# A change to a kernel

A Trainium2 kernel in Tile. Each change is traced through the code before it is run; then its result is given, and at the end why.

## The inputs

From the reference program:

~~~python
D_MODEL = 1024
BATCH = 1
SEQ = 1024
DEPTH = 1
D_MIX = D_MODEL
HG_HEADS = 4
HG_DK = 128
HG_DV = 128
HG_WIDTH = HG_HEADS * HG_DV
HG_CHUNK = 64
SG_GROUPS = 4
SG_CH = 128
SG_WIDTH = SG_GROUPS * SG_CH
SG_CHUNK = 128
IN_COLS = 3 * HG_HEADS * HG_DK + HG_WIDTH + 2 * SG_WIDTH
SPLIT_POINTS = (HG_HEADS * HG_DK, 2 * HG_HEADS * HG_DK, 2 * HG_HEADS * HG_DK + HG_WIDTH,
                2 * HG_HEADS * HG_DK + 2 * HG_WIDTH)
MOE_GROUPS = 4
MOE_EXPERTS_PER_GROUP = 8
MOE_EXPERTS = MOE_GROUPS * MOE_EXPERTS_PER_GROUP
MOE_TOP_K = 2
MOE_HIDDEN = 512
MOE_BLOCK = 128
ALPHA = (2.0 * DEPTH) ** 0.25
BETA = (8.0 * DEPTH) ** -0.25
LN_EPS = 1e-5
RMS_EPS = 1e-6
kernel_name = "hymba_hgrn2_gmlp_hiermoe_deepnorm_adaln"
_first_inputs = setup_inputs
_narrow_inputs = setup_inputs
~~~

The reference program's inputs, by name, type and shape:

~~~text
x: float32 [1, 1024, 1024]
c: float32 [1, 1024]
w_ada: float32 [1, 1024, 6144]
b_ada: float32 [1, 6144]
w_in: float32 [1, 1024, 3072]
lb_logits: float32 [2, 512]
hg_norm_w: float32 [1, 128]
sg_ln_g: float32 [1, 512]
sg_ln_b: float32 [1, 512]
sg_w: float32 [1, 4, 128, 128]
sg_b: float32 [1, 4, 128]
w_out: float32 [1, 1024, 1024]
ln1_g: float32 [1, 1024]
ln1_b: float32 [1, 1024]
router_group_w: float32 [1, 1024, 4]
router_group_b: float32 [1, 4]
router_expert_w: float32 [1, 4, 1024, 8]
router_expert_b: float32 [1, 4, 8]
w_up: float32 [1, 32, 1024, 1024]
w_down: float32 [1, 32, 512, 1024]
ln2_g: float32 [1, 1024]
ln2_b: float32 [1, 1024]
~~~

## The kernel

This version passes the check below. Parts that the changes do not touch are left out, as marked.

~~~python
from collections import deque
from contextlib import ExitStack
import concourse.bass as bass
import concourse.tile as tile
from concourse import mybir
from concourse.bass import ds
from concourse._compat import with_exitstack
F32 = mybir.dt.float32
F32R = mybir.dt.float32r
BF16 = mybir.dt.bfloat16
I32 = mybir.dt.int32
U32 = mybir.dt.uint32
U8 = mybir.dt.uint8
AF = mybir.ActivationFunctionType
OP = mybir.AluOpType
AX = mybir.AxisListType
PSUM = bass.MemoryType.PSUM
ALPHA = 2.0 ** 0.25
LN_EPS = 1e-5
RMS_EPS = 1e-6
P = 128
T = 1024
D = 1024
# ... lines 24 to 55 stand in the diff
MX = (2, 0, 0, 2)
MG = 1
M0 = 2
G1 = 5
G2 = 7
W8 = 0
WM = 0
# ... lines 63 to 73 left out
COLS = [slice(0, 512), slice(512, 1024)]
@with_exitstack
def tile_hybrid_moe_layer(
    ctx: ExitStack, tc: tile.TileContext,
    x: bass.AP, c: bass.AP, w_ada: bass.AP, b_ada: bass.AP, w_in: bass.AP, lb_logits: bass.AP,
    hg_norm_w: bass.AP, sg_ln_g: bass.AP, sg_ln_b: bass.AP, sg_w: bass.AP, sg_b: bass.AP,
    w_out: bass.AP, ln1_g: bass.AP, ln1_b: bass.AP, rg_w: bass.AP, rg_b: bass.AP,
    re_w: bass.AP, re_b: bass.AP, w_up: bass.AP, w_down: bass.AP, ln2_g: bass.AP, ln2_b: bass.AP,
    out: bass.AP,
):
    nc = tc.nc
    V, S, G, PE = nc.vector, nc.scalar, nc.gpsimd, nc.tensor
    dram = ctx.enter_context(tc.tile_pool(name="dram", bufs=1, space=bass.MemoryType.DRAM))
# ... lines 87 to 96 left out
    ps = start.enter_context(tc.tile_pool(name="ps0", bufs=1, space=PSUM, reuse_waits="tile"))
    ctx.enter_context(tc.manual_schedule())
    pools = [(ps, 2)]
# ... lines 100 to 107 left out
    def row_bcast(ap, n):
        return bass.AP(tensor=ap.tensor, offset=ap.offset, ap=[[0, P], [1, n]])
    def load(dst, src):
        nc.sync.dma_start(dst, src)
    QP, Fg, TL, Vv_ = (p1.tile([P, 2048], F32, name=n) for n in ("QP", "Fg", "TL", "Vv"))
    vec = [p1.tile([P, 1024], F32, name=f"vec{i}") for i in range(5)]
    wct, sgc = (wsg[:, sl].rearrange("p (h t) -> p h t", h=NH) for sl in (slice(0, 512), slice(512, 1024)))
    g2p = cst([P, 1024], F32, "g2p")
# ... lines 116 to 118 left out
    h2d = dram.tile([T, D], F32, name="h2d")
    xad = dram.tile([T + P, D], F32, name="xad")
    wd = dram.tile([2 * T, 1], F32, name="wd")
# ... lines 122 to 138 left out
    wraw = [p2.tile([P, 2, 512], F32, name=f"wr{k}") for k in range(3)]
# ... lines 140 to 157 left out
    def w_split(u):
        if u < len(units):
            hi, lo, w = (t[:, :, 256 * (u in LATE):] for t in (whi[u % 2], wlo[u % 2], wraw[u % 3]))
            S.activation(hi, w, AF.Copy)
            (G if u % 3 == 2 and u > W8 else V).tensor_tensor(lo, w, hi, op=OP.subtract)
# ... lines 163 to 167 left out
    def xw_split(k):
        w = x_raw(k // 2)[:, k % 2]
        S.activation(xhi[:, k % 2], w, AF.Copy)
        G.tensor_tensor(xlo[:, k % 2], w, xhi[:, k % 2], op=OP.subtract)
    def w_split_row(k):
        u, j = divmod(k, 2)
        hi, lo, w = (t[:, j] for t in (whi[u % 2], wlo[u % 2], wraw[u % 3]))
        S.activation(hi, w, AF.Copy)
        (V if k in WV else G).tensor_tensor(lo, w, hi, op=OP.subtract)
# ... lines 177 to 190 left out
    G.iota(jp, pattern=[[1, P]], base=0, channel_multiplier=-1)
    ident = cst([P, P], F32, "ident")
    V.tensor_scalar(ident, jp, 0.0, None, op0=OP.is_equal)
    ones = cst([P, P], F32, "ones")
    V.memset(ones, 1.0)
    ptr = sm((P, 24))
    PE.transpose(ptr, small, ident[0:24, 0:24])
# ... lines 198 to 200 left out
    S.activation(cact, sv[:, 0:8], AF.Silu)
# ... lines 202 to 208 left out
    def ada1_sum(j, ks):
        w, ac = ada1_tile(j), ada1_acc(j)
        for k in ks:
# ... lines 212 to 216 left out
        if ks[-1] == 7 and MG:
            V.tensor_tensor(ac[:, 0], ac[:, 0], ac[:, 1], op=OP.add)
    def ada1_turn(j):
        p, ac = sm((P, 2)), ada1_acc(j)
        for a in range(2):
            for k in range(2 - MG):
                PE.matmul(p[:, a:a + 1], ac[:, k, a * P:(a + 1) * P], ones[:, 0:1], start=k == 0, stop=k == 1 - MG)
        return p
    def h_turn(half, k):
        p = sm()
        for i in range(4):
            PE.transpose(p[:, i * P:(i + 1) * P], x_tile(half, k)[:, i], ident)
        return p
    htmp = [vec[4][:, sl] for sl in COLS]
    def h_hi(k, p, between=lambda: None):
        S.activation(hTh[k], p, AF.Identity, bias=sh1[:, k:k + 1], scale=sc1[:, k:k + 1])
        between()
        S.activation(htmp[k % 2], p, AF.Identity, bias=sh1[:, k:k + 1], scale=sc1[:, k:k + 1])
    def h_lo(k):
        V.tensor_tensor(hTl[k], htmp[k % 2], hTh[k], op=OP.subtract)
# ... lines 237 to 249 left out
    def tl(lv, pair):
        if lv == 0:
            t, o, n = Fg, 0, 2048
        elif lv < 7:
# ... lines 254 to 257 left out
    def diag(c4):
# ... lines 259 to 261 left out
        V.tensor_tensor(Ab[c4], p, ident[:, None, :].to_broadcast([P, 4, P]), op=OP.mult)
        if c4 % 2:
            sl = slice((c4 // 2) * 1024, (c4 // 2 + 1) * 1024)
            V.tensor_tensor(QP[:, sl], QP[:, sl], Fg[:, sl], op=OP.mult)
    def level(lv, c4):
# ... lines 267 to 269 left out
        for hd in range(4):
            PE.matmul(p[:, hd], chd(KS)[:, c4, hd],
                      chd(QP)[:, c4, hd].rearrange("p (b two i) -> p b two i", two=2, i=h)[:, :, 1, :],
                      start=True, stop=True)
        V.copy_predicated(Ab[c4].rearrange("p d (b two i) -> p d b two i", two=2, i=h)[:, :, :, 1, :],
                          masks[lv].rearrange("p (b i) -> p b i", i=h)[:, None].to_broadcast([P, 4, nb, h]), p)
        if c4 % 2:
            pr = c4 // 2
            sl = slice(pr * 1024, (pr + 1) * 1024)
            tv = tl(lv, pr).rearrange("p (b two) -> p b two", two=2)
            n2 = 512 >> lv
            qv = QP[:, sl].rearrange("p (b two i) -> p b two i", two=2, i=h)[:, :, 1, :]
            kv = KS[:, sl].rearrange("p (b two i) -> p b two i", two=2, i=h)[:, :, 0, :]
# ... lines 283 to 285 left out
    def hgrn_items():
        items = [lambda c4=c4: diag(c4) for c4 in range(4)]
        for lv in range(7):
            items += [lambda lv=lv, c4=c4: level(lv, c4) for c4 in range(4)]
        return items
# ... lines 291 to 294 left out
    def out_items(half):
        def turn_k(c4):
            pk = sm((P, 4, P))
            for hd in range(4):
                PE.transpose(pk[:, hd], chd(KS)[:, c4, hd], ident)
            S.activation(KT, pk, AF.Copy)
        def mix(c4):
# ... lines 302 to 308 left out
            S.activation(ya, p, AF.Copy)
            S.activation(sq, p, AF.Square)
            V.tensor_reduce(r, sq, axis=AX.X, op=OP.add)
# ... lines 312 to 325 left out
        def scale(c4):
# ... lines 327 to 330 left out
        def turn_y(c4):
            pt = sm((P, 4, P))
            for hd in range(4):
                PE.transpose(pt[:, hd], ya[:, hd], ident)
            S.activation(yA[half][:, :, c4 * P:(c4 + 1) * P], pt, AF.Copy)
        last = half == 1
        items = []
        for c4 in range(5):
            if c4:
                items.append(lambda c4=c4: scale(c4 - 1))
            if c4 < 4 and not (last and c4 == 3):
                items.append(lambda c4=c4: turn_k(c4))
            else:
                items.append(lambda: None)
# ... lines 345 to 356 left out
    def gmlp_norms():
        def stats():
            for i in range(4):
                V.bn_aggr(vmv[:, i], vst[:, i])
            sd = vmv[:, :, 1]
            V.tensor_scalar(sd, sd, LN_EPS, None, op0=OP.add)
            S.activation(sd, sd, AF.Sqrt)
        def norm():
            sd = vmv[:, :, 1]
# ... lines 366 to 384 left out
    def ada2_step(i):
        k, j = divmod(i, 4)
        w = halves(y1a)[i % 2]
        if i < 4:
            S.activation(av[j], w, AF.Copy, scale=cact[:, k:k + 1])
        elif j:
            S.activation(w, w, AF.Copy, scale=cact[:, k:k + 1])
# ... lines 392 to 403 left out
    def ada2_items():
        st = {}
        def bc(j):
            r = []
            for sl in COLS:
                p = sm()
                PE.matmul(p, ones, av[j][:, sl], start=True, stop=True)
                r.append((p, sl))
# ... lines 412 to 415 left out
        def b():
            for p, sl in bc(0):
                S.activation(g1p[:, sl], p, AF.Identity, bias=1.0)
# ... lines 419 to 423 left out
        def d():
# ... lines 425 to 427 left out
            S.activation(vag, vag, AF.Copy, scale=ALPHA)
            S.activation(vab, vab, AF.Copy, scale=ALPHA)
        return [a, b, lambda: None, c_, d]
    before = cst([P, P], BF16, "before")
# ... lines 432 to 442 left out
    def const_small():
        ptr = sm((P, 16))
        PE.transpose(ptr, small2, ident[0:16, 0:16])
        V.tensor_copy(sv[:, 24:40], ptr)
    def const_lb():
        l0, l1 = sv[:, 24:28], sv[:, 28:32]
        V.tensor_tensor(lm, l0, l1, op=OP.max)
        V.tensor_tensor(le[:, 0], l0, lm, op=OP.subtract)
        V.tensor_tensor(le[:, 1], l1, lm, op=OP.subtract)
# ... lines 452 to 456 left out
    def const_iotas():
        si = uu_[:, 256:320].bitcast(I32)
        G.iota(si, pattern=[[0, 64]], base=0, channel_multiplier=1)
        for lv in range(7):
            h = 1 << lv
            ti = uu_[:, 320 + 64 * lv:384 + 64 * lv].bitcast(I32)
            G.iota(ti, pattern=[[2 * h, 64 // h], [1, h]], base=h, channel_multiplier=0)
        imp = dict(allow_small_or_imprecise_dtypes=True)
        G.iota(iota, pattern=[[1, 256]], base=0, channel_multiplier=0, **imp)
        G.iota(pv, pattern=[[1, 1]], base=0, channel_multiplier=1, **imp)
        G.iota(aid1, pattern=[[256, 8], [1, 2]], base=1, channel_multiplier=2, **imp)
        G.iota(thr, pattern=[[128, 7]], base=128, channel_multiplier=0, **imp)
        G.iota(gcol, pattern=[[1, 4], [0, 8]], base=0, channel_multiplier=0, **imp)
# ... lines 470 to 483 left out
    def const_router():
        V.tensor_scalar(sent, pv, 2.0, 2.0 * T + 1.0, op0=OP.mult, op1=OP.add)
        V.tensor_scalar(before, jp, 0.0, None, op0=OP.is_gt)
# ... lines 487 to 496 left out
    def const_gmlp():
        upto = uu_[:, 128:256]
        V.tensor_scalar(upto, jp, 0.0, None, op0=OP.is_ge)
        pw = sm((P, NH, P))
        for g in range(NH):
            PE.transpose(pw[:, g], sgraw[:, g, :], ident)
        V.tensor_tensor(wct, pw, upto[:, None, :].to_broadcast([P, NH, P]), op=OP.mult)
    def const_gmlp2():
        pr = sm((P, NH, P))
        PE.matmul(pr, ones, wct, start=True, stop=True)
# ... lines 507 to 515 left out
    def warm():
        for _ in range(WM):
            PE.matmul(ax[1], ones, x_tile(0, 0).rearrange("p i n -> p (i n)"), start=True, stop=True)
    def first_mm(k, part=range(6)):
        u, j = divmod(k, 2)
        for i in part:
            p, hi, lo = (a[i], whi[u % 2], wlo[u % 2]) if i < 4 else (ax[i - 4], xhi, xlo)
            sl = slice(i % 4 * P, (i % 4 + 1) * P)
# ... lines 524 to 528 left out
    def unit_mm(u, a, after, part=range(4)):
        half, b, kc = units[u]
        hi, lo = whi[u % 2], wlo[u % 2]
        for i in part:
            sl = slice(i * P, (i + 1) * P)
# ... lines 534 to 545 left out
    def evac(half, b, i, p):
        pc = p.rearrange("p (c t) -> p c t", c=4)
        if b == 0:
            S.activation(chd(QP)[:, :, i], pc, AF.Silu)
        elif b == 1:
# ... lines 551 to 554 left out
        elif b == 2:
            S.activation(Vv[:, i], p, AF.Copy)
        elif b == 3:
            S.activation(gs[:, i], p, AF.Silu)
            g3 = gs[:, i].rearrange("p (h v) -> p h v", h=4)
            G.tensor_tensor(g3, g3, gnw[:, None, :].to_broadcast([P, 4, P]), op=OP.mult)
        elif b == 5:
# ... lines 562 to 611 left out
    for u, (half, b, kc) in enumerate(units):
        if u < 4:
            continue
        if u == 4:
            start.close()
            pools[0] = (proj.enter_context(tc.tile_pool(name="ps", bufs=1, space=PSUM, reuse_waits="tile")), 4)
# ... lines 618 to 652 left out
        if u == 27:
            while bg:
                run_bg()
        unit_mm(u, a, after, range(2, 4) if u in LATE else range(4))
# ... lines 657 to 659 left out
        if kc == 3:
            if b == 1:
                bg.extend(hgrn_items())
            elif b == 3:
                bg.extend(out_items(half))
            elif b == 5:
                bg.extend(gmlp_norms())
            elif half == 0 and b == 4:
                bg.extend(gmlp_mixes(0))
    while bg:
        run_bg()
    gs0, gs1 = halves(gs_)
    ring = more + [wsg, gs0] + [h for t in (vn_, y0a, y0b, y1a, uu_) for h in halves(t)] + [gs1]
    RAW = []
    SEQ = [(0, k) for k in range(8)]
# ... lines 675 to 680 stand in the diff
    def w_rows(x, k):
        return wup[x, k * P:(k + 1) * P, :] if k < 8 else wdown[x, (k - 8) * P:(k - 7) * P, :]
    def w_at(e, k):
        if e < FIXED:
            return w_rows(e, k)
        if e not in reg:
            reg[e] = nc.values_load(ordp[0:1, e:e + 1], engines=[mybir.EngineType.SP], min_val=0, max_val=NE - 1,
                                    skip_runtime_bounds_check_because="there are 32 experts")
        return w_of(reg[e], k)
    def w_of(x, k):
        return (wup[ds(x, 1), k * P:(k + 1) * P, :] if k < 8 else wdown[ds(x, 1), (k - 8) * P:(k - 7) * P, :])[0]
# ... lines 692 to 697 stand in the diff
            late.popleft()(unused.popleft())
    proj.close()
    outp = ExitStack()
# ... lines 701 to 709 stand in the diff
        wl.append(pw.tile([P, 1024], F32R, name=f"wl{k}"))
    ps3 = outp.enter_context(tc.tile_pool(name="ps3", bufs=1, space=PSUM, reuse_waits="tile"))
    pa = [ps3.tile([P, 512], F32, name=f"pa{n}") for n in range(2)]
    pl = ps3.tile([P, 40], F32, name="pl")
    pr = ps3.tile([P, NE], F32, name="pr")
    ptab = ps3.tile([P, 256], F32, name="tab")
    def sm(shape=(P, 512)):
# ... lines 717 to 721 left out
    nhp = cst([P, NE], I32, "nhp")
    aidp = cst([P, 2, NE], I32, "aidp")
    tokp = cst([P, 2, NE], I32, "tokp")
# ... lines 725 to 735 left out
    G.memset(beside[:, 0:FIXED], 2)
    G.memset(beside[:, BIG].rearrange("p (g j) -> p g j", j=4)[:, :, 0], 2)
    G.iota(place, pattern=[[1, NE]], base=0, channel_multiplier=0, **imp)
    G.iota(place[:, FIXED:BIG.start], pattern=[[1, BIG.start - FIXED]], base=8, channel_multiplier=0, **imp)
    G.iota(spread[:, :, 0], pattern=[[1, 5]], base=FIXED, channel_multiplier=0, **imp)
    G.iota(spread[:, :, 1:4], pattern=[[3, 5], [1, 3]], base=5 + BIG.start, channel_multiplier=0, **imp)
# ... lines 742 to 747 left out
    def y_split(tt):
        half, c4 = divmod(tt, 4)
        yh, yl = yhb[tt % 2], ylb[tt % 2]
        for i, y in enumerate((yA[half], yB[half])):
            ysl = y[:, :, c4 * P:(c4 + 1) * P]
            S.activation(yh[:, 4 * i:4 * i + 4], ysl, AF.Copy)
            V.tensor_tensor(yl[:, 4 * i:4 * i + 4], ysl, yh[:, 4 * i:4 * i + 4], op=OP.subtract)
# ... lines 755 to 759 left out
    def o_mm(tt, n, ks, p=None, sl=None):
        yh, yl = yhb[tt % 2], ylb[tt % 2]
        p, sl = (pa[n], COLS[n]) if sl is None else (p, sl)
        for k in ks:
            PE.matmul(p, yh[:, k], wh[k][:, sl], start=k == 0, stop=False)
            PE.matmul(p, yh[:, k], wl[k][:, sl], start=False, stop=False)
            PE.matmul(p, yl[:, k], wh[k][:, sl], start=False, stop=k == 7)
    def o_sum(tt, n):
        r, sl = rt(tt), COLS[n]
# ... lines 769 to 771 left out
    def ln_a(b, st=None):
        V.bn_aggr(mv1[:, b], st1[:, b] if st is None else st)
        S.activation(mv1[:, b, 1:2], mv1[:, b, 1:2], AF.Sqrt, bias=eps)
    def ln_b(b):
        mu, sd = mv1[:, b, 0:1], mv1[:, b, 1:2]
        V.reciprocal(sd, sd)
        V.scalar_tensor_tensor(mu, mu, -1.0, sd, op0=OP.mult, op1=OP.mult)
        return mu, sd
    def quarter(q):
        return slice(q * 256, (q + 1) * 256)
    def o_sum_last(q, p):
        r, sl = rt(7), quarter(q)
# ... lines 784 to 786 left out
    def o_mod_last():
        r, h2 = rt(7), h2t(7)
        mu, sd = mv1[:, 1, 0:1], mv1[:, 1, 1:2]
        def a(sl):
            V.scalar_tensor_tensor(h2[:, sl], r[:, sl], mu, vA[:, sl], op0=OP.subtract, op1=OP.mult)
        def b(sl):
            V.scalar_tensor_tensor(h2[:, sl], h2[:, sl], sd, vB[:, sl], op0=OP.mult, op1=OP.add)
        return [lambda: a(COLS[0]), lambda: V.reciprocal(sd, sd), lambda: b(COLS[0]),
                lambda: a(COLS[1]), lambda: b(COLS[1])]
    def o_norm_last():
        S.activation(rt(7), rt(7), AF.Identity, bias=mv1[:, 1, 0:1], scale=mv1[:, 1, 1:2])
    def o_norm(tt):
        r = rt(tt)
        nm, rs = ln_b(tt % 2)
        for sl in COLS:
            S.activation(r[:, sl], r[:, sl], AF.Identity, bias=nm, scale=rs)
    def o_mod(tt, n):
        r, h2, sl = rt(tt), h2t(tt), COLS[n]
# ... lines 805 to 808 left out
        G.tensor_tensor(xa, rt(tt), vag, op=OP.mult)
        G.tensor_tensor(xa, xa, vab, op=OP.add)
        if tt < 7:
            x_store(tt)
    def x_store(tt):
        xa = halves(Vv_)[tt % 2]
        G.dma_start(xad[tt * P:(tt + 1) * P, :], xa)
        if tt == 0:
            G.dma_start(xad[T:T + P, :], xa)
    def o_router(tt):
        PE.matmul(pl, ones[0:1, :], rb, start=True, stop=False)
# ... lines 820 to 824 left out
    def o_turn(tt, n):
        p = sm((P, 4, P))
        for i in range(4):
            k = 4 * n + i
            PE.transpose(p[:, i], h2t(tt)[:, k * P:(k + 1) * P], ident)
        S.activation(h2T[tt % 2][:, 4 * n:4 * n + 4], p, AF.Copy)
# ... lines 831 to 834 left out
    def o_keep_logits(tt, pl=pl):
        S.activation(gl8[:, tt], pl[:, 0:4], AF.Copy)
    def route(tt, pl=pl):
# ... lines 838 to 854 left out
        def rows():
            V.tensor_tensor(Rt, iota[:, None, 0:P].to_broadcast([P, 2, P]),
                            pc2[:, 0, :, None].to_broadcast([P, 2, P]), op=OP.is_equal)
        def cols(kk):
            V.tensor_scalar(Ct[:, kk], iota, pc2[:, 1, kk:kk + 1], aid1[:, tt, kk:kk + 1], op0=OP.is_equal, op1=OP.mult)
        def table():
            for kk in range(2):
                PE.matmul(ptab, Rt[:, kk], Ct[:, kk], start=(tt == 0 and kk == 0), stop=(tt == 7 and kk == 1),
                          skip_group_check=True)
        first = [
# ... lines 865 to 874 left out
        second = [
            lambda: V.tensor_tensor(rk2, E, pr[:, None, :].to_broadcast([P, 2, NE]), op=OP.mult),
            lambda: V.tensor_tensor(esum, esum, E, op=OP.add),
            lambda: V.tensor_reduce(rk, rk2, axis=AX.X, op=OP.add),
            lambda: V.tensor_tensor(ge, rk[:, :, None].to_broadcast([P, 2, 7]),
                                    thr[:, None, :].to_broadcast([P, 2, 7]), op=OP.is_ge),
            lambda: V.tensor_reduce(bk, ge, axis=AX.X, op=OP.add),
            lambda: V.scalar_tensor_tensor(pc2[:, 1], bk, 32.0, idf, op0=OP.mult, op1=OP.add),
            lambda: V.scalar_tensor_tensor(pc2[:, 0], bk, -128.0, rk, op0=OP.mult, op1=OP.add),
            rows, lambda: cols(0), lambda: cols(1)]
        return first, ranks, second, table
    def weights():
        gx = sct([P, 8, 4], F32, "gx")
        pe = sct([P, 8, 2], F32, "pe")
        den = sct([P, 2, 8], F32, "den")
        V.tensor_tensor(gx, gl8, gm8[:, :, 0:1].to_broadcast([P, 8, 4]), op=OP.subtract)
        V.tensor_tensor(pe, em8[:, :, 0:2], em8[:, :, 0:1].to_broadcast([P, 8, 2]), op=OP.subtract)
        S.activation(gx, gx, AF.Exp)
        S.activation(pe, pe, AF.Exp)
        V.tensor_reduce(den[:, 0], gx, axis=AX.X, op=OP.add)
        V.tensor_reduce(den[:, 1], pe, axis=AX.X, op=OP.add)
        V.tensor_tensor(den[:, 0], den[:, 0], den[:, 1], op=OP.mult)
        V.reciprocal(den[:, 0], den[:, 0])
        V.tensor_tensor(w12, pe, den[:, 0, :, None].to_broadcast([P, 8, 2]), op=OP.mult)
        nc.sync.dma_start(wd.rearrange("(t p k) o -> p t (k o)", p=P, k=2), w12)
    def run(ops, m=None):
        for _ in range(len(ops) if m is None else min(m, len(ops))):
            ops.pop(0)()
# ... lines 903 to 905 left out
    def wo_split(k):
        S.activation(wh[k], wo_raw[k % len(wo_raw)], AF.Copy)
        (G if k in WK else V).tensor_tensor(wl[k], wo_raw[k % len(wo_raw)], wh[k], op=OP.subtract)
# ... lines 909 to 923 left out
    for tt in range(1, 8):
# ... lines 925 to 928 left out
        first, ranks, second, table = todo if todo else ([], lambda: None, [], lambda: None)
        run(o_sum(tt - 1, 1))
        ln_a((tt - 1) % 2)
        run(first, 5)
        o_norm(tt - 1)
        run(first)
# ... lines 935 to 948 left out
        else:
# ... lines 950 to 954 left out
            p3 = sm((P, 256))
            o_mm(7, 1, range(5), p3, quarter(3))
            o_logits(6)
            o_mm(7, 1, range(5, 8), p3, quarter(3))
        table()
        todo = route(tt - 1)
        for _ in range({2: 6, 4: 4, 6: 5}.get(tt, 0)):
# ... lines 962 to 986 stand in the diff
    def g2p_sum(n):
        PE.matmul(pa[n], ones, g2p[:, COLS[n]], start=True, stop=True)
    def g2p_done():
# ... lines 990 to 1008 stand in the diff
    g2p_sum(0)
    spin(K1, 1)
    run(mods, 1)
    run(first, 1)
    run(mods, 2)
    o_turn(7, 0)
    run(first, 1)
    run(mods, 1)
    run(first)
# ... lines 1018 to 1025 left out
    o_keep_logits(7, pl7)
    if GE:
        g2p_done()
    o_norm_last()
    table()
    xg = halves(KS)
    for t in xg:
# ... lines 1033 to 1040 stand in the diff
    run(first)
    ranks()
    run(second)
    pc = sm((P, NE))
    for kk in range(2):
        PE.matmul(pc, ones_b, esum[:, kk], start=kk == 0, stop=kk == 1)
    table()
# ... lines 1048 to 1051 left out
    V.tensor_scalar(nbf, pc, 127.0, None, op0=OP.add)
    V.tensor_copy(nb, nbf)
    V.tensor_single_scalar(nh, nb, 4, op=OP.logical_shift_right)
    V.tensor_copy(nhp[:, 0:FIXED], nh[:, 0:FIXED])
# ... lines 1056 to 1058 left out
    def entries(dst, src, z):
        V.tensor_scalar(z, src, 0.0, sent, op0=OP.is_equal, op1=OP.mult)
        V.scalar_tensor_tensor(dst, src, -1.0, z, op0=OP.add, op1=OP.add)
    def tokens(sl):
        V.tensor_single_scalar(tokp[:, :, sl], aidp[:, :, sl], 1, op=OP.logical_shift_right)
    entries(aidp[:, :, 0:FIXED], tab[:, 0:2, 0:FIXED], z[:, 0:2 * FIXED].rearrange("p (b e) -> p b e", b=2))
    tokens(slice(0, FIXED))
    def count(src, x, engines, most):
        return nc.values_load(src[0:1, x:x + 1], engines=engines or mybir.ALL_ENGINES, min_val=0, max_val=most,
                              skip_runtime_bounds_check_because="there are 1024 tokens")
    def gather(t, tcol, rows=slice(0, P)):
        G.indirect_dma_start(out=t[rows], out_offset=None, in_=h2d,
                             in_offset=bass.IndirectOffsetOnAxis(ap=tcol[rows], axis=0),
                             bounds_check=T - 1, oob_is_err=False)
    def by_size(n, f, base=0):
        with tc.If(n > base + 9) as some:
            with tc.If(n > base + 11) as many:
                f(slice(0, P))
            with many.Else():
                with tc.If(n > base + 10) as more:
                    f(slice(0, 64))
                with more.Else():
                    f(slice(0, 48))
        with some.Else():
            with tc.If(n > base + 8) as more:
                f(slice(0, 32))
            with more.Else():
                f(slice(0, 16))
    def rows_of(e):
        return count(nhp, e, [mybir.EngineType.Pool], 71)
    def gather_first(e):
        if e < NE:
            by_size(rows_of(e), lambda rows: gather(xg[e % 2], tokp[:, 0, e:e + 1], rows))
    gather_first(0)
    gather_first(1)
    spin(KW, 0)
    x_store(7)
# ... lines 1096 to 1124 stand in the diff
        V.tensor_tensor(m, kr, ident[0:32, 0:32], op=OP.mult)
        V.tensor_reduce(kcol, m, axis=AX.X, op=OP.add)
        entries(aidf, ptab[:, 0:64], z2)
        V.tensor_scalar(m, kr, kcol, None, op0=OP.is_gt)
        V.tensor_reduce(rank, m, axis=AX.X, op=OP.add)
        V.tensor_scalar(kcol, kcol, pv[0:32], 1.0 / 32.0, op0=OP.add, op1=OP.mult)
        V.tensor_scalar(perm, place[0:32], rank, None, op0=OP.is_equal)
        V.tensor_scalar(cb, ones[0:32], kcol, None, op0=OP.mult)
    def reorder():
        pt = tp()
        for b in range(2):
            PE.transpose(pt[0:32, b], aidf[:, b * NE:(b + 1) * NE], ident)
        S.activation(aT, pt[0:32, 0:2], AF.Copy)
        pq = tp()
        for b in range(2):
            PE.matmul(pq[:, 0, b * NE:(b + 1) * NE], aT[:, b], perm, start=True, stop=True)
        PE.matmul(pq[:, 0, 64:96], cb, perm, start=True, stop=True)
        PE.matmul(pq[0:1, 0, 96:128], pv[0:32], perm, start=True, stop=True)
        V.tensor_copy(ordp[:, rest], pq[0:1, 0, 96 + FIXED:128])
        V.tensor_copy(aidp[:, :, rest], pq[:, 0, 0:64].rearrange("p (b e) -> p b e", b=2)[:, :, rest])
        V.tensor_scalar(nbp, pq[:, 0, 64:96], 127.0, None, op0=OP.add)
# ... lines 1146 to 1378 stand in the diff
        free = list(unused)
        for e in range(NE):
            done = 1 + (e in TWO)
            ne = count(nbl, e, None, 8)
            with tc.If(ne > done):
                x = e if e < FIXED else count(ordp, e, None, NE - 1)
                with tc.For_i(done, ne, 1) as j:
                    V.tensor_copy(icol[:, 1:2], aid[:, ds(j * NE + x, 1)])
                    V.tensor_single_scalar(icol[:, 0:1], icol[:, 1:2], 1, op=OP.logical_shift_right)
                    gather(xg[2], icol[:, 0:1])
# ... lines 1389 to 1408 stand in the diff
        nc.sync.dma_start(rt[tt], xad[tt * P:(tt + 1) * P, :])
    st8 = p4.tile([P, 8, 2, 6], F32, name="st8")
    mv8 = p4.tile([P, 8, 2], F32, name="mv8")
    def t_ops(tt):
        r, mode = rt[tt], TMODE[tt]
        mu, sd = mv8[:, tt, 0:1], mv8[:, tt, 1:2]
        def moments():
            for n, sl in enumerate(COLS):
                V.bn_stats(st8[:, tt, n], r[:, sl])
        def root(scale=1.0):
            S.activation(sd, sd, AF.Sqrt, bias=eps, scale=scale)
        def shift():
            if TSTAT[tt] == "V":
                V.scalar_tensor_tensor(mu, mu, -1.0, sd, op0=OP.mult, op1=OP.mult)
            else:
                V.tensor_tensor(mu, mu, sd, op=OP.mult)
        def part(q, sl, fused, e):
# ... lines 1426 to 1428 left out
            elif q:
                V.scalar_tensor_tensor(r[:, sl], r[:, sl], sd, v[:, sl], op0=OP.mult, op1=OP.add)
            else:
                V.scalar_tensor_tensor(r[:, sl], r[:, sl], mu, v[:, sl],
                                       op0=OP.subtract if TSTAT[tt] == "V" else OP.add, op1=OP.mult)
        def both(q):
            e = {"p": (G, G), "F": (V, V), "A": (G, V), "B": (V, G), "X": (V, V), "q": (G, G)}[mode][q]
            for sl in COLS if tt == 7 else [slice(0, D)]:
                part(q, sl, mode == "F", e)
                if q and tt == 7:
                    nc.sync.dma_start(out[0, tt * P:(tt + 1) * P, sl], r[:, sl])
            if q and tt < 7:
                nc.sync.dma_start(out[0, tt * P:(tt + 1) * P, :], r)
# ... lines 1442 to 1450 stand in the diff
            ops.append(lambda: V.tensor_scalar(r, r, mu, sd, op0=OP.subtract if TSTAT[tt] == "V" else OP.add,
                                               op1=OP.mult))
        elif mode != "F":
            ops += [shift, lambda: S.activation(r, r, AF.Identity, bias=mu, scale=sd)]
        return ops + [lambda: both(0), lambda: both(1)]
    t_all = [t_ops(tt) for tt in range(8)]
# ... lines 1457 to 1461 left out
def kernel(**inputs):
# ... lines 1463 to 1467 left out
    for name in _INS:
        a = np.ascontiguousarray(inputs[name])
        arrays[f"in_{name}"] = a
        args.append(nc.dram_tensor(f"in_{name}", a.shape, mybir.dt.from_np(a.dtype), kind="ExternalInput").ap())
    o = nc.dram_tensor("out_0", (1, T, D), F32, kind="ExternalOutput").ap()
# ... lines 1473 to 1476 left out
~~~

## The check

Each version is built for the chip and then run in the instruction-level simulator with its race detector on. The run must end, and the outputs must be finite and agree with the reference within bounds. A version can fail by a data race, a semaphore race, a deadlock, NaN or inf, wrong values, a read of memory that it has not written, or a refusal by the build. The simulator fills memory that was never written with NaN and refuses most reads of bytes that still belong to an earlier tile. Tile gives a tile its slot at its first write; tiles of one tag take their slots in the order in which the code first writes them, while other ready work may be reordered; a deadlock over slots is found when the kernel is built.

## Change 1, to the kernel above

~~~diff
--- before.py
+++ after.py
@@ -24,32 +24,11 @@
 NH = 4
 HALF = 512
 NE = 32
-RING = 17
-EARLY = 7
+PE_RING = 17
+P4_RING = 7
 FIXED = 3
 BIG = slice(5, 25)
 CO = (1, 2)
-LEAD = 5
-ENDS = {3: 0, 7: 4, 11: 8}
-NS = LEAD + max(k - q + 1 for k, q in ENDS.items())
-POOLK = (1, 3, 6, 10)
-S0 = 8
-S1 = 10
-SI = 10
-GA = 10
-TF = 4
-TH = 2
-GS = 0
-FS = 2
-HS = 8
-TH2 = 5
-TS = 11
-WT = (0, 3)
-WG = 1
-CA = 2
-RE = 3
-HOLD = (9, 10)
-ALONE = (0, NE - 1)
 HL = 5
 WK = (6,)
 WR = 1
@@ -675,6 +654,7 @@
     for e in range(1, NE):
         SEQ += [(e, k) for k in range(8)] + [(e - 1, k) for k in range(8, 12)]
     SEQ += [(NE - 1, k) for k in range(8, 12)]
+    ordered = []
     unused = deque(ring)
     late = deque()
     reg = {}
@@ -692,6 +672,8 @@
     def eload():
         i = len(RAW)
         if i < len(SEQ):
+            if SEQ[i][0] >= FIXED and not ordered:
+                return
             RAW.append(unused.popleft())
             load(RAW[i], w_at(*SEQ[i]))
         elif late:
@@ -701,9 +683,9 @@
     p3 = ctx.enter_context(tc.tile_pool(name="p3", bufs=1, side="right", reuse_waits="tile"))
     Rt = p3.tile([P, 2, P], F32R, name="Rt")
     Ct = p3.tile([P, 2, 256], F32R, name="Ct")
-    yhb, ylb = ([p3.tile([P, 8, P], F32R, name=f"{n}{i}") for i in range(2)] for n in ("yh", "yl"))
     whp = ExitStack()
     pw = whp.enter_context(tc.tile_pool(name="pw", bufs=1, side="right", reuse_waits="tile"))
+    yhb, ylb = ([pw.tile([P, 8, P], F32R, name=f"{n}{i}") for i in range(2)] for n in ("yh", "yl"))
     wh, wl = [], []
     for k in range(8):
         wh.append(pw.tile([P, 1024], F32R, name=f"wh{k}"))
@@ -962,25 +944,13 @@
             eload()
     whp.close()
     pe = ctx.enter_context(tc.tile_pool(name="pe", bufs=1, side="right", reuse_waits="tile"))
-    ehi, elo = [], []
-    for i in range(8):
-        ehi.append(pe.tile([P, 1024], F32R, name=f"ehi{i}"))
-        elo.append(pe.tile([P, 1024], F32R, name=f"elo{i}"))
-    W, N = {}, {}
+    ext = [pe.tile([P, 8, P], F32, name=f"ext{i}") for i in range(3)]
+    for i in range(PE_RING):
+        unused.append(pe.tile([P, 1024], F32, name=f"pring{i}"))
+    for i in range(PE_RING):
+        eload()
+    N = {}
     TWO = [*range(FIXED), *range(BIG.start, BIG.stop, 4)]
-    def split(raw, j, eng):
-        S.activation(ehi[j], raw, AF.Copy)
-        eng.tensor_tensor(elo[j], raw, ehi[j], op=OP.subtract)
-        return ehi[j], elo[j]
-    def split_early(i, eng):
-        S.activation(ehi[i], RAW[i], AF.Copy)
-        if eng:
-            split_rest(i, eng)
-    def split_rest(i, eng):
-        eng.tensor_tensor(elo[i], RAW[i], ehi[i], op=OP.subtract)
-        W[i] = ehi[i], elo[i]
-        unused.append(RAW[i])
-        eload()
     def spin(n, bank):
         for _ in range(n):
             PE.matmul(pa[bank][:, 0:256], ones, g2p[:, 0:256], start=True, stop=True)
@@ -990,19 +960,14 @@
         for n, sl in enumerate(COLS):
             S.activation(g2p[:, sl], pa[n], AF.Identity, bias=1.0)
     pl7 = sm((P, 40))
-    split_early(0, G)
-    split_early(1, G)
     o_keep_logits(6)
     first, ranks, second, table = todo
     run(o_sum_last(2, p2))
     run(first, 2)
-    split_early(2, G)
-    split_early(3, G)
     for op in o_sum_last(3, p3):
         op()
         run(first, 1)
     ln_a(1, st4)
-    split_early(4, G)
     run(first, 1)
     mods = o_mod_last()
     PE.matmul(pl7, ones[0:1, :], rb, start=True, stop=False)
@@ -1033,8 +998,6 @@
         if ZM:
             G.memset(t, 0.0)
     o_keep(7)
-    for i in range(5, EARLY):
-        split_early(i, None)
     if not GE:
         g2p_done()
     first, ranks, second, table = route(7, pl7)
@@ -1096,29 +1059,19 @@
     entries(aid, ptab, z)
     mixer.close()
     p4 = ctx.enter_context(tc.tile_pool(name="p4", bufs=1, reuse_waits="tile"))
-    ehi.append(p4.tile([P, 1024], F32R, name="ehi8"))
-    elo.append(p4.tile([P, 1024], F32R, name="elo8"))
     eyo = [p4.tile([P, 1024], F32, name=f"yo{i}") for i in range(2)]
-    ecp = p4.tile([P, 1024], F32, name="ecp")
     act, act2 = (p4.tile([P, 512], F32, name=n) for n in ("act", "act2"))
     xg.append(p4.tile([P, 1024], F32, name="xg2"))
-    exh = yhb + [p4.tile([P, 8, P], F32R, name="exh")]
-    for i in range(len(ring), RING):
+    for i in range(P4_RING):
         unused.append(p4.tile([P, 1024], F32, name=f"ring{i}"))
         eload()
-    exl = ylb + [p4.tile([P, 8, P], F32R, name="exl")]
-    ehh, ehl, ehl2 = (p4.tile([P, 4, P], F32R, name=n) for n in ("ehh", "ehl", "ehl2"))
-    ehh2 = Ct.rearrange("p a (b n) -> p (a b) n", b=2)
+    eh, eh2 = (p4.tile([P, 4, P], F32, name=n) for n in ("eh", "eh2"))
     *wr, wr2 = (p4.tile([P, 1], F32, name=f"wr{i}") for i in range(3))
-    few, many = (p4.tile([P, NE], F32, name=n) for n in ("few", "many"))
     kr, m, perm, cb = (act2[0:32, o:o + n] for o, n in ((0, 32), (32, 32), (64, 32), (96, 128)))
     kcol, rank = act2[0:32, 224:225], act2[0:32, 225:226]
     aidf, z2, nbp = act2[:, 226:290], act2[:, 290:354], act2[:, 354:386]
     aT = act[0:32, 0:256].rearrange("p (b n) -> p b n", b=2)
     rest = slice(FIXED, NE)
-    def sizes(sl):
-        V.tensor_scalar(few[:, sl], nhp[:, sl], 11.5, None, op0=OP.is_lt)
-        V.tensor_scalar(many[:, sl], nhp[:, sl], 11.5, None, op0=OP.is_gt)
     def places():
         V.scalar_tensor_tensor(kr, pc[0:32], 32.0, iota[0:32, 0:NE], op0=OP.mult, op1=OP.subtract)
         V.tensor_scalar(kr[:, 0:FIXED], iota[0:32, 0:FIXED], -1.0, 1.0e6, op0=OP.mult, op1=OP.add)
@@ -1146,233 +1099,185 @@
         tokens(rest)
         V.tensor_copy(nbp.bitcast(I32), nbp)
         V.tensor_single_scalar(nhp[:, rest], nbp.bitcast(I32)[:, rest], 4, op=OP.logical_shift_right)
-        sizes(rest)
         V.tensor_single_scalar(nbl, nhp, 3, op=OP.logical_shift_right)
         V.tensor_tensor(nb, nbl, beside, op=OP.is_gt)
         V.tensor_reduce(nmax, nb, axis=AX.X, op=OP.max)
     nmax = cst([P, 1], I32, "nmax")
-    sizes(slice(0, FIXED))
     places()
-    split_rest(5, V)
-    for t in (*xg[2:], ecp, *wr, wr2):
+    for t in (*xg[2:], *eyo, act, *wr, wr2):
         G.memset(t, 0.0)
     outp.close()
     ps4 = ctx.enter_context(tc.tile_pool(name="ps4", bufs=1, space=PSUM, reuse_waits="tile"))
-    pup, pup2, pdn = ([ps4.tile([P, 512], F32, name=f"{t}{n}") for n in range(2)] for t in ("up", "ov", "dn"))
+    pup, pup2, pdn = (ps4.tile([P, 2, 512], F32, name=t) for t in ("up", "ov", "dn"))
     def tp():
         return ps4.tile([P, 4, P], F32, name="tp", bufs=2)
-    def ahead(i):
-        if i < len(SEQ) and i not in W:
-            W[i] = split(RAW[i], i % NS, G if SEQ[i][1] in POOLK else V)
-            unused.append(RAW[i])
-            eload()
     def gather_second(e):
         if e in TWO:
             n = rows_of(e)
             with tc.If(n > 15):
                 by_size(n, lambda rows: gather(xg[2], tokp[:, 1, e:e + 1], rows), 8)
-    def turn(b, x=None):
-        ps = []
+    def turn_tokens(b):
         for n in range(2):
-            p = tp() if x is None else pdn[n].rearrange("p (j t) -> p j t", j=4)
+            p = tp()
             for j in range(4):
                 k = 4 * n + j
                 PE.transpose(p[:, j], xg[b][:, k * P:(k + 1) * P], ident)
-            ps.append(p)
-        for n in range(2):
-            sl = slice(4 * n, 4 * n + 4)
-            if x is None:
-                S.activation(exh[b][:, sl], ps[n], AF.Copy)
+            if n:
+                V.tensor_copy(ext[b][:, 4:8], p)
             else:
-                S.activation(exh[b][:, sl, 0:64], ps[n][:, :, 0:64], AF.Copy)
-                S.activation(exh[b][:, sl, 64:], ps[n][:, :, 64:], AF.Copy, scale=many[:, x:x + 1])
-            V.tensor_tensor(exl[b][:, sl], ps[n], exh[b][:, sl], op=OP.subtract)
-            if x == 0 or x and n:
-                sl = slice(4 * n * (x == 0), 4 * n + 4)
-                V.scalar_tensor_tensor(exh[b][:, sl, 64:], exl[b][:, sl, 0:64], few[:, x:x + 1], exh[b][:, sl, 64:],
-                                       op0=OP.mult, op1=OP.add)
+                S.activation(ext[b][:, 0:4], p, AF.Copy)
     def turn_first(e):
         if e < NE:
-            b = e % 2
-            turn(b, e)
+            turn_tokens(e % 2)
             gather_first(e + 2)
-    def mm(p, xh, xl, w, first, last):
-        for n in range(2):
-            for q, (x, y) in enumerate(((xh, w[0]), (xh, w[1]), (xl, w[0]))):
-                PE.matmul(p[n], x, y[:, COLS[n]], start=first and q == 0, stop=last and q == 2)
-    def up(b, p, ks, w):
+    def turn_second(e):
+        if e in TWO:
+            with tc.If(N[e] > 15):
+                turn_tokens(2)
+    def gate_up(w, m, j):
+        return w.rearrange("p (a b n) -> p a b n", a=2, b=m)[:, :, j]
+    def up_whole(p, x, ks, w):
         for k in ks:
-            mm(p, exh[b][:, k], exl[b][:, k], w[k], k == 0, k == 7)
-    def up_main(b, k, w, parts):
-        for n in range(2):
-            for q in parts:
-                PE.matmul(pup[n], exh[b][:, k], w[q][:, COLS[n]], start=k + q == 0, stop=k + q == 8)
-    def up_low(b, ks, w):
+            for h in range(2):
+                PE.matmul(p[:, h], x[:, k], gate_up(w[k], 2, h), start=k == 0, stop=k == 7)
+    def up_parts(m, p, x, ks, w):
+        r = P // m
+        o = p[:, 0].rearrange("p (a n) -> p a n", a=2)[:, :, 0:512 // m]
+        for k in ks:
+            for j in range(m):
+                PE.matmul(o[j * r:(j + 1) * r], x[:, k, 0:r], gate_up(w[k], m, j), start=k == 0, stop=k == 7)
+    def down_whole(p, h, ks, w):
         for k in ks:
             for n in range(2):
-                PE.matmul(pup[n], exl[b][:, k], w[k][0][:, COLS[n]], start=False, stop=False)
-    def down(p, ks, w, hh, hl):
+                PE.matmul(p[:, n], h[:, k - 8], w[k][:, COLS[n]], start=k == 8, stop=k == 11)
+    def down_parts(m, p, h, ks, w):
+        r, c = P // m, 4 // m
         for k in ks:
-            mm(p, hh[:, k - 8], hl[:, k - 8], w[k], k == 8, k == 11)
+            j, i = divmod(k - 8, c)
+            for q in range(m):
+                PE.matmul(p[q * r:(q + 1) * r, 0, 0:D // m], h[:, i, j * r:(j + 1) * r],
+                          w[k][:, q * (D // m):(q + 1) * (D // m)], start=k == 8, stop=k == 11)
+    def by_parts(n, whole, parts):
+        with tc.If(n > 9) as some:
+            with tc.If(n > 11) as many:
+                whole()
+            with many.Else():
+                parts(2)
+        with some.Else():
+            parts(4)
+    def up(e, ks, w):
+        b = e % 2
+        def whole():
+            up_whole(pup, ext[b], ks, w)
+            if e in TWO:
+                with tc.If(N[e] > 15):
+                    up_whole(pup2, ext[2], ks, w)
+        by_parts(N[e], whole, lambda m: up_parts(m, pup, ext[b], ks, w))
+    def down(e, ks, w):
+        p = pd(e)
+        def whole():
+            down_whole(p, eh, ks, w)
+            if e in TWO:
+                with tc.If(N[e] > 15):
+                    down_whole(pup2, eh2, ks, w)
+        by_parts(N[e], whole, lambda m: down_parts(m, p, eh, ks, w))
     def pd(e):
         return pup2 if e == NE - 1 and e not in TWO else pdn
     def hidden(a, p):
-        S.activation(a, p[0], AF.Silu)
-        V.tensor_tensor(a, p[1], a, op=OP.mult)
-    def up_copy(e):
-        for n in range(2):
-            S.activation(ecp[0:64, COLS[n]], pup[n][64:128], AF.Copy, scale=few[0:64, e:e + 1])
-    def gate(e):
-        return act2 if e == NE - 1 and e not in TWO else eyo[e % 2][:, 0:512]
-    def up_sum(e, n):
-        V.tensor_tensor((act, gate(e))[n], pup[n], ecp[:, COLS[n]], op=OP.add)
-    def up_silu():
-        S.activation(act, act, AF.Silu)
-    def up_gate(e):
-        V.tensor_tensor(act, gate(e), act, op=OP.mult)
-    def turn_hidden(a, hh, hl, parts=1):
-        m = 4 // parts
-        for q in range(parts):
-            p = tp()
-            sl = slice(q * m, (q + 1) * m)
-            for j in range(q * m, (q + 1) * m):
-                PE.transpose(p[:, j], a[:, j * P:(j + 1) * P], ident)
-            S.activation(hh[:, sl], p[:, sl], AF.Copy)
-            V.tensor_tensor(hl[:, sl], p[:, sl], hh[:, sl], op=OP.subtract)
+        a = a.rearrange("p (h n) -> p h n", h=2)
+        S.activation(a, p[:, :, 0:256], AF.Silu)
+        V.tensor_tensor(a, p[:, :, 256:512], a, op=OP.mult)
+    def turn_hidden(a, h):
+        p = tp()
+        for j in range(4):
+            PE.transpose(p[:, j], a[:, j * P:(j + 1) * P], ident)
+        S.activation(h, p, AF.Copy)
     def gather_weight(e, kk):
         G.indirect_dma_start(out=(wr2 if kk else wr[e % 2]), out_offset=None, in_=wd,
                              in_offset=bass.IndirectOffsetOnAxis(ap=aidp[:, kk, e:e + 1], axis=0),
                              bounds_check=2 * T - 1, oob_is_err=False)
-    def finish(yo, p, w, tcol, size=None, base=0):
-        for n in range(2):
-            V.scalar_tensor_tensor(yo[:, COLS[n]], p[n], w, g2p[:, COLS[n]], op0=OP.mult, op1=OP.mult)
-        def scatter(rows):
-            G.indirect_dma_start(out=xad, out_offset=bass.IndirectOffsetOnAxis(ap=tcol[rows], axis=0),
-                                 in_=yo[rows], in_offset=None, bounds_check=T + P - 1, oob_is_err=True,
-                                 compute_op=OP.add)
-        if size is None:
-            scatter(slice(0, P))
-        else:
-            by_size(size, scatter, base)
-    def up_rest(e, ks, w):
-        if e not in TWO:
-            with tc.If(N[e] > 11):
-                up_low(e % 2, ks, w)
-            return
-        with tc.If(N[e] > 11):
-            with tc.If(N[e] > 15) as two:
-                up_low(e % 2, ks, w)
-                up(2, pup2, ks, w)
-            with two.Else():
-                up_low(e % 2, ks, w)
-    def turn_second(e):
-        if e not in TWO:
-            return
-        with tc.If(N[e] > 15):
-            turn(2)
+    def result(yo, p, w, m=1):
+        r, c = P // m, D // max(m, 2)
+        for n in range(max(m, 2)):
+            rows, src = slice(0, r), (p[n * r:(n + 1) * r, 0, 0:c] if m > 1 else p[:, n])
+            V.scalar_tensor_tensor(yo[rows, n * c:(n + 1) * c], src, w[rows], g2p[rows, n * c:(n + 1) * c],
+                                   op0=OP.mult, op1=OP.mult)
+    def scatter(yo, tcol, rows):
+        G.indirect_dma_start(out=xad, out_offset=bass.IndirectOffsetOnAxis(ap=tcol[rows], axis=0),
+                             in_=yo[rows], in_offset=None, bounds_check=T + P - 1, oob_is_err=True,
+                             compute_op=OP.add)
+    def finish(e):
+        yo = eyo[e % 2]
+        by_parts(N[e], lambda: result(yo, pd(e), wr[e % 2]), lambda m: result(yo, pd(e), wr[e % 2], m))
+        by_size(rows_of(e), lambda rows: scatter(yo, tokp[:, 0, e:e + 1], rows))
     def hidden_second(e):
-        if e not in TWO:
-            return
-        with tc.If(N[e] > 15):
-            hidden(act2, pup2)
+        if e in TWO:
+            with tc.If(N[e] > 15):
+                hidden(act2, pup2)
     def turn_hidden_second(e):
-        if e not in TWO:
-            return
-        with tc.If(N[e] > 15):
-            gather_weight(e, 1)
-            turn_hidden(act2, ehh2, ehl2)
-    def down_second(e, ks, w):
-        if e not in TWO:
-            return
-        with tc.If(N[e] > 15):
-            down(pup2, ks, w, ehh2, ehl2)
+        if e in TWO:
+            with tc.If(N[e] > 15):
+                gather_weight(e, 1)
+                turn_hidden(act2, eh2)
     def finish_second(e):
-        if e not in TWO:
-            return
-        with tc.If(N[e] > 15):
-            finish(eyo[1 - e % 2], pup2, wr2, tokp[:, 1, e:e + 1], N[e], 8)
+        if e in TWO:
+            with tc.If(N[e] > 15):
+                yo = eyo[1 - e % 2]
+                result(yo, pup2, wr2)
+                by_size(N[e], lambda rows: scatter(yo, tokp[:, 1, e:e + 1], rows), 8)
     l2 = []
     def late_v(t):
         nc.sync.dma_start(t, row_bcast((ln2_g, ln2_b)[len(l2)], 1024))
         l2.append(t)
     late.extend([late_v] * 2)
+    def count_all(e):
+        N[e] = count(nhp, e, [mybir.EngineType.PE, mybir.EngineType.DVE]
+                     + [mybir.EngineType.Activation, mybir.EngineType.Pool] * (e in TWO), 71)
+    place_of = {ek: i for i, ek in enumerate(SEQ)}
+    def weights_of(e, ks):
+        return {k: RAW[place_of[e, k]] for k in ks}
+    def release(e, ks):
+        for k in ks:
+            unused.append(RAW[place_of[e, k]])
+            eload()
+    count_all(0)
     turn_first(0)
-    for i in range(6, EARLY):
-        split_rest(i, V)
     gather_second(0)
-    def count_all(e):
-        N[e] = count(nhp, e, [mybir.EngineType.PE] + [mybir.EngineType.Activation, mybir.EngineType.DVE,
-                                                      mybir.EngineType.Pool] * (e in TWO), 71)
-    count_all(0)
     turn_second(0)
-    for i, (e, k) in enumerate(SEQ):
-        if k == FS and e > 1:
-            finish_second(e - 2)
-        if (k != 7 or e not in ALONE) and not (e == NE - 2 and k in HOLD):
-            ahead(i + LEAD)
-        if i == RE:
+    def last_of(e):
+        down(e, range(8, 12), weights_of(e, range(8, 12)))
+        release(e, range(8, 12))
+        finish(e)
+        finish_second(e)
+    for e in range(NE):
+        up(e, range(4), weights_of(e, range(4)))
+        release(e, range(4))
+        if e == 0:
             reorder()
-        if k < 8:
-            b = e % 2
-            if k == CA and e + 1 < NE:
-                count_all(e + 1)
-            up_main(b, k, W[i], (0, 1) if k < 7 else (0,))
-            if k == TH and e:
-                turn_hidden(act, ehh, ehl, 2)
-            if k == TF:
-                turn_first(e + 1)
-            if (e, k) == WT:
-                weights()
-            if k == WG and e:
-                gather_weight(e - 1, 0)
-            if k == TH2 and e:
-                turn_hidden_second(e - 1)
-            if k in ENDS:
-                up_rest(e, range(ENDS[k], k + 1), {q: W[i - k + q] for q in range(ENDS[k], k + 1)})
-            if k == 7:
-                up_main(b, k, W[i], (1,))
-                up_copy(e)
-                if e in ALONE:
-                    up_sum(e, 0)
-                    up_sum(e, 1)
-                    up_silu()
-                    up_gate(e)
-                    ahead(i + LEAD)
-                    hidden_second(e)
-                if e == 0:
-                    turn_second(1)
-            if k == GS:
-                gather_second(e + 1)
-        else:
-            down(pd(e), [k], {k: W[i]}, ehh, ehl)
-            if e + 1 < NE:
-                if k == 8 and e == NE - 2:
-                    gather_weight(e + 1, 0)
-                if k == S0 and e + 1 not in ALONE:
-                    up_sum(e + 1, 0)
-                if k == S1 and e + 1 not in ALONE:
-                    up_sum(e + 1, 1)
-                if k == SI and e + 1 not in ALONE:
-                    up_silu()
-                if k == GA and e + 1 not in ALONE:
-                    up_gate(e + 1)
-                if k == HS and e + 1 not in ALONE:
-                    hidden_second(e + 1)
-            if k == TS and e + 2 < NE:
-                turn_second(e + 2)
-            if k in ENDS:
-                down_second(e, range(ENDS[k], k + 1), {q: W[i - k + q] for q in range(ENDS[k], k + 1)})
-            if k == 11:
-                if e == NE - 2:
-                    turn_hidden(act, ehh, ehl, 2)
-                    for q in HOLD:
-                        ahead(i + q - 11 + LEAD)
-                finish(eyo[e % 2], pd(e), wr[e % 2], tokp[:, 0, e:e + 1], rows_of(e))
-                if e == NE - 2:
-                    finish_second(e)
-                    turn_hidden_second(e + 1)
-                elif e == NE - 1:
-                    finish_second(e)
+            ordered.append(True)
+            while unused and len(RAW) < len(SEQ):
+                eload()
+            weights()
+        if e + 1 < NE:
+            count_all(e + 1)
+        if e:
+            turn_hidden(act, eh)
+            turn_hidden_second(e - 1)
+            gather_weight(e - 1, 0)
+        up(e, range(4, 8), weights_of(e, range(4, 8)))
+        release(e, range(4, 8))
+        hidden(act, pup)
+        hidden_second(e)
+        turn_first(e + 1)
+        if e:
+            last_of(e - 1)
+        if e + 1 < NE:
+            gather_second(e + 1)
+            turn_second(e + 1)
+    gather_weight(NE - 1, 0)
+    turn_hidden(act, eh)
+    turn_hidden_second(NE - 1)
+    last_of(NE - 1)
     icol = cst([P, 2], I32, "icol")
     most = count(nmax, 0, None, 1)
     with tc.If(most > 0):
@@ -1389,20 +1294,20 @@
                     G.indirect_dma_start(out=wr2, out_offset=None, in_=wd,
                                          in_offset=bass.IndirectOffsetOnAxis(ap=icol[:, 1:2], axis=0),
                                          bounds_check=2 * T - 1, oob_is_err=False)
-                    turn(2)
+                    turn_tokens(2)
                     w = {}
                     for k in range(12):
-                        t = free[k % len(free)]
+                        t = w[k] = free[k % len(free)]
                         G.dma_start(t, w_of(x, k) if e >= FIXED else w_rows(e, k))
-                        w[k] = split(t, k % NS, V)
                         if k < 8:
-                            up(2, pup2, [k], w)
+                            up_whole(pup2, ext[2], [k], w)
                         else:
-                            down(pdn, [k], w, ehh2, ehl2)
+                            down_whole(pdn, eh2, [k], w)
                         if k == 7:
                             hidden(act2, pup2)
-                            turn_hidden(act2, ehh2, ehl2)
-                    finish(eyo[0], pdn, wr2, icol[:, 0:1])
+                            turn_hidden(act2, eh2)
+                    result(eyo[0], pdn, wr2)
+                    scatter(eyo[0], icol[:, 0:1], slice(0, P))
     l2g, l2b = l2
     rt = [unused.popleft() for _ in range(8)]
     for tt in range(8):
@@ -1442,9 +1347,9 @@
         if TSTAT[tt] == "V":
             ops = [moments, lambda: V.bn_aggr(mv8[:, tt], st8[:, tt]), root]
         else:
-            ops = [lambda: S.activation(ecp, r, AF.Copy, accum_out=mu),
+            ops = [lambda: S.activation(eyo[0], r, AF.Copy, accum_out=mu),
                    lambda: V.tensor_scalar(mu, mu, -1.0 / D, None, op0=OP.mult),
-                   lambda: S.activation(ecp, r, AF.Square, bias=mu, accum_out=sd),
+                   lambda: S.activation(eyo[0], r, AF.Square, bias=mu, accum_out=sd),
                    lambda: root(1.0 / D)]
         ops.append(lambda: V.reciprocal(sd, sd))
         if mode == "q":
~~~

### Trace

1. The hunks in order.
- Constants: `RING`, `EARLY` and the schedule constants go; `PE_RING = 17` and `P4_RING = 7` come.
- `ordered = []`, and a gate in `eload` for experts `>= FIXED`.
- `yhb`, `ylb` move from pool `p3` to `pw`.
- Pool `pe`: `ehi`/`elo` give way to three `ext` tiles [128, 8, 128] F32 and 17 `pring` tiles; the splits go.
- The `split_early` calls go.
- Pool `p4`: `ecp`, `exh`, `exl`, `few`, `many` go; `eh`, `eh2` in F32; 7 ring tiles.
- Memsets now cover `eyo` and `act`; `pup`, `pup2`, `pdn` become [128, 2, 512] PSUM tiles; new `up_parts`, `down_parts`, `by_parts`, `result`, `finish`, and a new expert loop.
- Overflow loop: plain F32 matmuls on the `free` tiles.
- Last norm: scratch `ecp` becomes `eyo[0]`.

2. Space. Per partition, `pe` grows from 16 × 4 KiB = 64 KiB to 20 × 4 KiB = 80 KiB. `p3` loses 4 × 4 KiB = 16 KiB, so the right side during the expert phase is unchanged, and so is `p3` + `pw` before it. `p4` loses `ehi8`, `elo8`, `ecp`, `exh`, `exl` (20 KiB) and 2 KiB of hidden tiles, and holds 28 KiB of ring. `len(more)` is left out, so the total cannot be formed. PSUM: 3 × 2 banks plus `tp` with `bufs=2` makes 8 banks.

3. The load gate. `SEQ[0:8]` is up of expert 0, then 12 entries per expert; (3, 0) sits at index 8 + 12 + 12 = 32. Until `ordered.append(True)` the gate returns at index 32, so `w_at` reads `ordp` only after `reorder()` has written `ordp[:, rest]`. Does `RAW[place_of[e, k]]` exist when asked? Down of expert 2 sits at 40 to 43, after the gate, but the `while unused` loop at e = 0 fills every free tile, at least 24 new ones plus the old ring. Each `release` then adds one load per tile. At the end, two released tiles go to `late_v`, and more than 12 remain for `free` and the eight `rt`. The queue holds.

4. Layout of `up_parts`. For m = 4, r = 32: `o` is [128, 2, 128], and `gate_up(w, 4, j)` gives columns j·128 and 512 + j·128. Rows 32j to 32j+31 then hold hidden block j: gate in columns 0:128, up in 256:384 of bank 0. In `down_parts`, c = 1 and `divmod(k - 8, 1)` gives j = k − 8, i = 0; `h[:, 0, j*32:(j+1)*32]` is the transpose of those rows, hidden block j against row block k − 8 of `wdown`. For m = 2, k = 10 gives j = 1, i = 0, hidden 256:384, matching row block 2. For the whole case, bank h holds gate and up for hidden h·256 onward, which `hidden` pairs correctly. The thresholds fit: `nh = (count + 127) >> 4`, so n ≤ 9 means at most 32 tokens and n ≤ 11 at most 64. The index arithmetic is sound.

5. PSUM flags. Each j starts its own group with `start=k == 0` in bank 0 but on its own partitions, 0, 32, 64, 96. The Trainium skill, PSUM — Partial Sum Buffer, states that a first matmul clears the written-bits only over the bank on the quadrants it writes, and that groups in different quadrants of a bank are independent. The interleaved groups therefore do not erase each other. The group stays open from `up(e, range(4))` to `up(e, range(4, 8))`, and the transposes between them write `tp`, a different bank.

6. What `hidden(act, pup)` reads. It is unconditional: `S.activation(a, p[:, :, 0:256], AF.Silu)` and `V.tensor_tensor(a, p[:, :, 256:512], a, ...)` cover all 128 partitions and all 512 columns of both banks. Who writes those bytes under the name `pup`? `up_whole` writes `p[:, h]` for h = 0, 1, everything. `up_parts` writes only `p[:, 0]`: for m = 2 all of bank 0, for m = 4 half of it; bank 1 is never touched. The memset line `for t in (*xg[2:], *eyo, act, *wr, wr2)` covers SBUF tiles only. `pup` is new in `ps4`, opened after `outp.close()`, so its banks last belonged to `pa`, `pl`, `pr`, `ptab` or the `sm` tiles of `ps3`. In the old code `up_main` wrote both `pup[n]` in full for every expert.

7. First trip, e = 0. The branch rests on `N[0]`. There are 1024 × 2 = 2048 assignments over 32 experts, a mean of 64. Expert 0 is a fixed expert, not one sorted by size. `whole()` needs n > 11, that is count ≥ 65. With count ≤ 64, `parts(2)` or `parts(4)` runs, and the Silu in `hidden(act, pup)` reads bank 1 of `pup`, bytes this tile has never written. The simulator refuses most reads of bytes that still belong to an earlier tile. With count ≥ 65, expert 0 fills both banks of `pup`, later experts read stale but owned and finite values, and `down_parts` picks only `h[:, i]` with i < c, so the stale blocks are unused. The routing of the drawn inputs is not printed; the fault depends on that count, and skewed routing puts the typical expert under the mean.

8. Down side. `result` with m = 4 reads `p[n*32:(n+1)*32, 0, 0:256]`, exactly what `down_parts` wrote; with m = 2, `p[n*64:..., 0, 0:512]`, likewise. The SBUF inputs `w[rows]` and `g2p[rows, ...]` both start at partition 0, and one input only is in PSUM. For n ≥ 1 the PSUM source starts at partition 32n or 64 while the output starts at 0; the removed `up_copy` moved 64:128 to 0:64 on ScalarE, and whether the build takes this on VectorE with two inputs is open. `by_size` scatters at most 32 rows for n ≤ 9 and 64 for n ≤ 11, all within the r rows written.

9. Second block. `pup2` is written by `up_whole` under `N[e] > 15` and read by `hidden_second(e)` before `last_of(e - 1)` reuses it for down. `eh2` for e − 1 is consumed in `last_of(e - 1)` before trip e + 1 rewrites it. `ext[2]` for e + 1 is turned after both `up(e, ...)` calls. `count_all` now loads DVE always, which `by_parts` in `finish` needs.

10. Tail. `eyo[0]` is memset and then only overwritten as scratch in the last norm, after its last scatter, a dependency on one named tile. In the overflow loop each `free` tile is consumed in the step that loads it.

11. Weighing. Arithmetic, flags and the load queue close. A build refusal, from space, the column tile at partition 96 or the shifted PSUM source, would come first but is not shown by the printed lines. The one fault traced to a failure is step 6 and 7: `hidden` reads all of `pup` while the parts path writes only bank 0. It is met on the first trip whenever expert 0 has at most 64 tokens, on every schedule. The forecast is a refused read of PSUM bytes not written under `pup`; a pass needs expert 0 to take the whole path.

Verdict before the run: it reads memory that it has not written, or goes out of bounds (chance of passing: 30 in 100).

### Result

The version read memory that it had not written, or went out of bounds.

~~~text
RuntimeError: Attempt to read data for psum tensor up_4278 (id: 209) accessed memory that's potentially conflicting with
  - pa0_2942 (line 694, id: 181)
  - pa1_2943 (line 694, id: 182)
~~~

## Trying a fix

Steps 6 and 7 found it: `up_4278` (id 209) is `pup`, and `pa0_2942` (181) and `pa1_2943` (182) are the earlier owners its read still meets. A repair must give both banks written, finite contents; one VectorE memset before the loop does.

~~~diff
--- before.py
+++ after.py
@@ -1110,4 +1110,5 @@
     ps4 = ctx.enter_context(tc.tile_pool(name="ps4", bufs=1, space=PSUM, reuse_waits="tile"))
     pup, pup2, pdn = (ps4.tile([P, 2, 512], F32, name=t) for t in ("up", "ov", "dn"))
+    V.memset(pup, 0.0)
     def tp():
         return ps4.tile([P, 4, P], F32, name="tp", bufs=2)
~~~

The memset writes all 1024 columns of `pup` before any branch, and VectorE may write F32 to PSUM. Each group begins with `start=True`, so no zero is wrongly accumulated; unused columns stay finite and `down_parts` skips them. `pdn` and `pup2` are read only where written, so need nothing. No space is added. The PSUM reads shifted in partition, the load queue and the overflow path remain risks behind the first fault. Chance of passing: 70 in 100.

The patched version passed the check.

The pass confirms that `hidden` no longer meets foreign bytes; the patched version was not run on a chip. The patch quiets the check: the surplus read stays, its results unused as before. "Must give both banks" is too strong: a `hidden` split by `by_parts` would also do, with `N[e]` loaded on ScalarE for every expert, which `count_all` does only for those in `TWO`. "Before any branch" is false: `gather_first(0)` already opens `tc.If` blocks; the memset comes before every branch that writes `pup`.

## Why change 1 failed

The deciding rule is the check's: most reads of bytes still belonging to an earlier tile are refused. Before the change `up_main` filled both `pup[n]` for every expert. The message names a tensor, not an instruction; by the code only `hidden(act, pup)` reads `pup`, and its Silu comes before the multiply that uses its output. By the code, only the checker objects: `pa` held finite matmul results, and `down_parts` uses only `h[:, i]` with i < c, blocks built from written columns (chip not run).

The trace in hindsight. The forecast was right. Steps 6 and 7 decided it. Step 10 is false in "memset and then only overwritten as scratch in the last norm": `result` also writes `eyo[0]`, in `finish` for even experts, in `finish_second` for odd ones and in the overflow loop. Step 3 is wrong in "at least 24 new ones plus the old ring" as what the `while unused` loop fills: an `eload()` call already filled each of the 17 `pring` tiles, so the loop fills only the tiles still free then; that the queue holds stands. Step 7 rested on a guess about routing; the result settles that expert 0 has at most 64 tokens. Step 2 left the SBUF total open on the left-out `more`. That doubt, the column tile at partition 96 and the shifted PSUM source in `result` are settled for the build, since the patched version keeps those lines. In the simulator the shifted source ran too, as expert 0 took a parts path; partition 96 ran only if some expert took m = 4.

To carry over. When a change adds runtime branches that write different parts of a newly allocated PSUM tile, compare each branch's written banks and columns with the access pattern of the unconditional reader that follows, on the first trip, before any full write.
